# A change to a kernel

A Trainium2 kernel in Tile. Each change is traced through the code before it is run; then its result is given, and at the end why.

## The inputs

From the reference program:

~~~python
D_MODEL = 1024
BATCH = 1
SEQ = 256
DEPTH = 1
N_HEADS = 8
HEAD_DIM = 64
ATTN_WIDTH = N_HEADS * HEAD_DIM
MOBA_BLOCK = 256
MOBA_TOPK = 3
Q_CHUNK = 64
ROPE_THETA = 500000.0
ROT_DIM = HEAD_DIM // 4
CONV_GROUPS = 8
CONV_WIDTH = 512
CONV_K = 3
D_FF = 2816
FFN_CONV_K = 3
GATE_WIDTH = 2 * D_MODEL
IN_WIDTH = 3 * ATTN_WIDTH + 3 * CONV_WIDTH + GATE_WIDTH
DEEPNORM_ALPHA = (2.0 * DEPTH) ** 0.25
DEEPNORM_BETA = (8.0 * DEPTH) ** -0.25
LN_EPS = 1e-5
kernel_name = "hybrid_moba_shortconv_convffn_deepnorm"
_drawn_inputs = setup_inputs
def setup_inputs(seed: int = 0) -> dict:
    key = jax.random.key(seed)
    ks = jax.random.split(key, 16)
    f32 = jnp.float32
    nrm = lambda k, shape, s: jax.random.normal(k, shape, f32) * s
    return {
        "x": jax.random.normal(ks[0], (BATCH, SEQ, D_MODEL), f32),
        "positions": jnp.broadcast_to(jnp.arange(SEQ, dtype=jnp.int32), (BATCH, SEQ)),
        "w_in": nrm(ks[1], (DEPTH, D_MODEL, IN_WIDTH), D_MODEL ** -0.5),
        "b_gate": nrm(ks[2], (DEPTH, GATE_WIDTH), 0.1),
        "w_attn_out": nrm(ks[3], (DEPTH, ATTN_WIDTH, D_MODEL), ATTN_WIDTH ** -0.5),
        "conv_w_mix": nrm(ks[4], (DEPTH, CONV_K, CONV_WIDTH), CONV_K ** -0.5),
        "w_conv_out": nrm(ks[5], (DEPTH, CONV_WIDTH, D_MODEL), CONV_WIDTH ** -0.5),
        "w_o": nrm(ks[6], (DEPTH, D_MODEL, D_MODEL), DEEPNORM_BETA * D_MODEL ** -0.5),
        "ln1_g": 1.0 + nrm(ks[7], (DEPTH, D_MODEL), 0.02),
        "ln1_b": nrm(ks[8], (DEPTH, D_MODEL), 0.02),
        "w_up": nrm(ks[9], (DEPTH, D_MODEL, 2 * D_FF), D_MODEL ** -0.5),
        "conv_w_ffn": nrm(ks[10], (DEPTH, FFN_CONV_K, 2 * D_FF), FFN_CONV_K ** -0.5),
        "w_down": nrm(ks[11], (DEPTH, D_FF, D_MODEL), DEEPNORM_BETA * D_FF ** -0.5),
        "ln2_g": 1.0 + nrm(ks[12], (DEPTH, D_MODEL), 0.02),
        "ln2_b": nrm(ks[13], (DEPTH, D_MODEL), 0.02),
    }
def setup_inputs(seed=0):
    import zlib
    import numpy as np
    out = dict(_drawn_inputs(seed))
    spreads = {}
    factors = {'b_gate': 5.188, 'ln1_g': 2.749, 'ln1_b': 2.867, 'ln2_g': 2.891, 'ln2_b': 2.747}
    for name, (base, spread) in spreads.items():
        noise = np.random.default_rng([zlib.crc32(name.encode()), seed]).standard_normal(out[name].shape)
        drawn = base * np.exp(spread * noise) if base else spread * noise
        out[name] = __import__('jax').numpy.asarray(drawn.astype(out[name].dtype))
    for name, factor in factors.items():
        out[name] = (out[name] * factor).astype(out[name].dtype)
    return out
~~~

## The kernel

This version passes the check below. Parts that the changes do not touch are left out, as marked.

~~~python
import math
from contextlib import ExitStack
import concourse.bass as bass
import concourse.tile as tile
from concourse import mybir
from concourse._compat import with_exitstack
F32 = mybir.dt.float32
F32R = mybir.dt.float32r
BF16 = mybir.dt.bfloat16
I32 = mybir.dt.int32
AF = mybir.ActivationFunctionType
ALU = mybir.AluOpType
P = 128
S = 256
D = 1024
KT = D // P
H = 8
HD = 64
AW = 512
CW = 512
# ... lines 21 to 29 left out
TWO_PI = 6.283185307179586
PI_LO = 3.1415925
MAGIC = 12582912.0
def two_pi_parts(n, bits):
    parts, rest = [], TWO_PI
    for _ in range(n):
        e = math.floor(math.log2(rest))
        q = 2.0 ** (e - bits + 1)
        c = math.floor(rest / q) * q
        parts.append(c)
        rest -= c
# ... lines 41 to 49 stand in the diff
    for c in range(1, GROUPS):
        order.append(("u", c))
        if c in DOWN_AFTER:
            order.append(("d", DOWN_AFTER.index(c)))
    done = sum(kind == "d" for kind, _ in order)
    return order + [("d", d) for d in range(done, GROUPS)]
DOWN_AFTER = (3, 5, 7, 9)
FFN_ORDER = ffn_order()
def plan():
    chunks, units, first = [], [], {}
    def chunk(*us):
        c, off = len(chunks), 0
        chunks.append([])
        for k, n, blocks in us:
            chunks[c].append(len(units))
            units.append((c, off, k, n, blocks))
            off += k * n
        assert off <= CHUNK
    def mark(name):
        first[name] = len(units)
    def cols(w, c0):
# ... lines 71 to 85 stand in the diff
        mark(("g", pr))
        cols("w_in", OFF_G + pr * 256)
    for half in range(2):
        for nm in ("ao", "co"):
            mark((nm, half))
            chunk(*[(4, 256, [(nm, 0, 4, half * 512 + u * 256, half * 512 + u * 256 + 256)]) for u in range(2)])
    mark("wo")
    for k in range(0, 8, 2):
        rows("w_o", k)
    for kind, c in [("u", 0)] + FFN_ORDER:
        mark((kind, c))
        if kind == "d":
            rows("w_dn", 2 * c)
            continue
# ... lines 100 to 104 left out
def transfers(chunks, units):
    out, at = [], 0
# ... lines 107 to 116 left out
def layer_kernel(ctx: ExitStack, tc: tile.TileContext, x, wpack, cpack, ln1_g, ln1_b, ln2_g, ln2_b, out):
    nc = tc.nc
    cst = ctx.enter_context(tc.tile_pool(name="cst", bufs=1))
    big = ctx.enter_context(tc.tile_pool(name="big", bufs=1))
    wp = ctx.enter_context(tc.tile_pool(name="wp", bufs=1))
    tmp = ctx.enter_context(tc.tile_pool(name="tmp", bufs=1))
    psum = ctx.enter_context(tc.tile_pool(name="psum", bufs=4, space=bass.MemoryType.PSUM))
    single = ExitStack()
    ps_pool = single.enter_context(tc.tile_pool(name="ps", bufs=4, space=bass.MemoryType.PSUM))
    ctx.enter_context(tc.manual_schedule())
    def acc_bank(name):
        return psum.tile([P, 512], F32, tag="acc", name=name)
# ... lines 129 to 143 stand in the diff
            t = wp.tile([P, CHUNK], F32, tag="raw", name=f"raw{i}", bufs=RAW_BUFS)
# ... lines 145 to 152 stand in the diff
    def split_start(u):
        issue_dma(units[u]["chunk"] + RAW_BUFS - 1)
        alloc(u, "h", "wh")
        alloc(u, "l", "wl")
    def split_h(u):
        issue_dma(units[u]["chunk"] + RAW_BUFS - 1)
        alloc(u, "h", "wh")
        nc.scalar.activation(units[u]["h"], raw_of(u), AF.Copy)
    def split_l(u):
        alloc(u, "l", "wl")
        nc.vector.tensor_tensor(units[u]["l"], raw_of(u), units[u]["h"].bitcast(F32), op=ALU.subtract)
    def raw_of(u):
        un = units[u]
        k, n = un["shape"]
        return raws[un["chunk"]][:, un["off"]:un["off"] + k * n].rearrange("p (k n) -> p k n", k=k)
    def split_part(u, k0, k1, eng=None):
        un = units[u]
        hl_split(un["h"][:, k0:k1], un["l"][:, k0:k1], raw_of(u)[:, k0:k1], eng)
    def split(u, eng=None):
        if u < len(units) and units[u]["h"] is None:
            split_start(u)
            split_part(u, 0, units[u]["shape"][0], eng)
    def hl_split(h, l, src, eng=None):
        nc.scalar.activation(h, src, AF.Copy)
        (eng or nc.vector).tensor_tensor(l, src, h.bitcast(F32), op=ALU.subtract)
# ... lines 178 to 196 left out
    PCOL = [slice(0, 128), slice(128, 384)]
    neghalf = cst.tile([P, 1], F32, name="neghalf")
    nc.gpsimd.memset(neghalf, -0.5)
    neghalf2 = cst.tile([P, 1], F32, name="neghalf2")
    invf = cst.tile([P, 8], F32, name="invf")
    for i, f in enumerate(INV_FREQ):
        nc.gpsimd.memset(invf[:, i:i + 1], f)
    consts = cst.tile([P, 162], F32, name="consts")
    nc.sync.dma_start(consts, cpack)
    posi = consts[:, 160:162].bitcast(I32)
    xT = big.tile([P, KT, 2, S], F32R, tag="xT", name="xT")
    xh, xl = xT[:, :, 0], xT[:, :, 1]
    def w_ffn(tap, j):
        return consts[:, tap * 44 + j:tap * 44 + j + 1]
    def bias_gate(j):
        return consts[:, 132 + j:133 + j]
# ... lines 213 to 237 stand in the diff
        nc.tensor.matmul(o, al, bh, start=False, stop=stop)
    def unit_rows(u, k0, banks, ah, al, first, last, ts=(0, 1)):
        un = units[u]
        nk = un["shape"][0]
        for t in ts:
            for k in range(nk):
                mm3(banks[t], ah[:, k0 + k, t * P:(t + 1) * P], al[:, k0 + k, t * P:(t + 1) * P],
                    un["h"][:, k, :], un["l"][:, k, :], first and k == 0, last and k == nk - 1)
    def unit_cols(u, o, bh, bl, n0=0):
        un = units[u]
        nk = un["shape"][0]
        for k in range(nk):
            wh, wl = un["h"][:, k, n0:n0 + P], un["l"][:, k, n0:n0 + P]
            nc.tensor.matmul(o, wh, bh[:, k, :], start=k == 0, stop=False)
            nc.tensor.matmul(o, wh, bl[:, k, :], start=False, stop=False)
            nc.tensor.matmul(o, wl, bh[:, k, :], start=False, stop=k == nk - 1)
    def unit_cols_wide(u, bank, b):
        un = units[u]
        nk = un["h"].shape[1]
        for k in range(nk):
            nc.tensor.matmul(bank, un["h"][:, k, :], b[:, k].rearrange("p a s -> p (a s)"), start=k == 0, stop=False)
        for k in range(nk):
            nc.tensor.matmul(bank[:, 0:S], un["l"][:, k, :], b[:, k, 0], start=False, stop=k == nk - 1)
    LA = 4
    cur = {"u": 0}
    def ahead(u):
        for v in range(cur["u"], u + LA + 1):
            split(v)
        cur["u"] = max(cur["u"], u + LA + 1)
# ... lines 267 to 275 stand in the diff
        nc.vector.transpose(out.rearrange("p q g i -> p g q i"), rows.rearrange("p (g q j) -> p g q j", g=4, j=32))
    qk = big.tile([P, 2, 2, AW], F32, tag="rows", name="qk")
    qks = big.tile([P, 2, QUADS, 2, 4, 32], F32, tag="x", name="qks")
    qkT = big.tile([P, 2, KT, S], F32R, tag="b16", name="qkT")
    vpt = big.tile([P, 3584], F32R, tag="c16", name="vpt")
    vp = vpt[:, 0:2048].rearrange("p (t g e d) -> p t g e d", t=2, g=4, e=4)
    PT = vpt[:, 2048:3584].rearrange("p (a j n) -> p a j n", a=2, j=2)
    aT = big.tile([P, 2, 4, S], F32R, tag="d8", name="aT")
    yT = big.tile([P, 2, 4, S], F32R, tag="e8", name="yT")
    TN = {}
    def rope(t):
        xv = qk[:, t].rearrange("p a (h d) -> p (a h) d", d=HD)[:, :, 0:16].rearrange("p h (i f) -> p h i f", i=2)
        a = scratch([P, 16, 2, 8], f"ra{t}")
        b = scratch([P, 16, 2, 8], f"rb{t}")
        co = cs[:, 0, t][:, None, None, :].to_broadcast([P, 16, 2, 8])
        si = cs[:, 1, t][:, None, None, :].to_broadcast([P, 16, 2, 8])
        nc.vector.tensor_tensor(a, xv, co, op=ALU.mult)
        nc.vector.tensor_tensor(b, xv, si, op=ALU.mult)
        nc.vector.tensor_tensor(xv[:, :, 0, :], a[:, :, 0, :], b[:, :, 1, :], op=ALU.subtract)
        nc.vector.tensor_tensor(xv[:, :, 1, :], a[:, :, 1, :], b[:, :, 0, :], op=ALU.add)
    def qk_turn(t):
# ... lines 297 to 312 stand in the diff
        return qkT[:, a, 2 * n:2 * n + 2, :].rearrange("p f (b i) -> p f b i", i=32)
    def qk_high(n):
        nc.scalar.activation(qk_part(0, n), qkl(n), AF.Copy)
    def qk_low(n):
        nc.vector.tensor_tensor(qk_part(1, n), qkl(n), qk_part(0, n).bitcast(F32), op=ALU.subtract)
    SB, SM, PR = {}, {}, {}
    def scores(ps):
        for p in ps:
            SB[p] = [ps_bank(f"s{p}_{j}") for j in range(2)]
        for p in ps:
            for t in range(2):
                n = (t + 1) * P
                for a, b in ((0, 0), (0, 1), (1, 0)):
                    for j in range(2):
                        hs = slice(j * HD, (j + 1) * HD)
                        nc.tensor.matmul(SB[p][j][:, t * 256:t * 256 + n], qkT[hs, a, p, t * P:(t + 1) * P],
                                         qkT[hs, b, 4 + p, 0:n], start=a + b == 0, stop=a == 1)
    def masked(p):
        st = tmp.tile([P, 16], F32, tag="st", name=f"st{p}", bufs=4)
        sm = scratch([P, 2, 384], f"sm{p}", tag="pr", bufs=PR_BUFS)
        for t in range(2):
            for j in range(2):
                nc.vector.tensor_tensor_reduce(
                    out=sm[:, j, PCOL[t]], in0=SB[p][j][:, t * 256:t * 256 + P * (t + 1)], in1=MASK[t], scale=SCALE,
                    scalar=-3.0e38, op0=ALU.add, op1=ALU.max, accum_out=st[:, 2 * t + j:2 * t + j + 1])
        nc.vector.tensor_scalar(st[:, 4:8], st[:, 0:4], -1.0, None, op0=ALU.mult)
        SM[p] = (sm, st)
    def exps(p):
        sm, st = SM[p]
        for t in range(2):
            for j in range(2):
                i = 2 * t + j
                nc.scalar.activation(sm[:, j, PCOL[t]], sm[:, j, PCOL[t]], AF.Exp, bias=st[:, 4 + i:5 + i],
                                     accum_out=st[:, 8 + i:9 + i])
        PR[p] = (sm, st)
    def normalize(p):
        pr, st = PR[p]
        nc.vector.reciprocal(st[:, 12:16], st[:, 8:12])
# ... lines 351 to 360 stand in the diff
    def probs_write(p):
        d = turned.tile([P, QUADS, 192], F32, tag="pt", name=f"pd{p}")
# ... lines 363 to 369 stand in the diff
                              d.rearrange("(b j) q r -> j b q r", b=QUADS)[:, :, q])
        TN["pl", p] = land.rearrange("p b m i -> p m b i")
    def probs_part(a):
        return PT[:, a].rearrange("p j (m b i) -> p (j m) b i", m=3, i=32)
    def probs_high(p):
        nc.scalar.activation(probs_part(0), TN["pl", p], AF.Copy)
    def probs_low(p):
        nc.vector.tensor_tensor(probs_part(1), TN.pop(("pl", p)), probs_part(0).bitcast(F32), op=ALU.subtract)
    def attend(p):
        PR[p, "o"] = [ps_bank(f"av{p}_{j}") for j in range(2)]
        for j in range(2):
            b = PR[p, "o"][j]
            v = [vp[:, t, p, 2 * j:2 * j + 2].rearrange("p e d -> p (e d)") for t in range(2)]
            nc.tensor.matmul(b.rearrange("p (a q) -> p a q", a=2), v[0], PT[:, :, j, 0:256], start=True, stop=False)
            nc.tensor.matmul(b.rearrange("p (a q) -> p a q", a=2)[:, :, 128:256], v[1], PT[:, :, j, 256:384],
                             start=False, stop=True)
    def attend_act(p):
        PR[p, "c"] = scratch([P, 2, S], f"ac{p}")
        for j in range(2):
            hs, ls = slice(j * HD, (j + 1) * HD), slice((1 - j) * HD, (2 - j) * HD)
            nc.scalar.activation(PR[p, "c"][hs, 0], PR[p, "o"][j][hs, S:2 * S], AF.Copy)
            nc.scalar.activation(PR[p, "c"][hs, 1], PR[p, "o"][j][ls, 0:S], AF.Copy)
    def attend_dve(p):
        c = PR[p, "c"]
# ... lines 394 to 447 stand in the diff
                                 start=k == 0 and p == 0, stop=k == KT - 1 and p == 2)
    split_start(1)
    issue_dma(RAW_BUFS - 1)
    nc.vector.tensor_copy(xh[:, 0, :], raws[0][:, 0:S])
# ... lines 452 to 479 stand in the diff
        CB["h"] = [scratch([P, CW], f"ch{t}") for t in range(2)]
        for t in range(2):
            nc.scalar.activation(CB["h"][t], GB["h"][t], AF.Copy)
    def conv_z(t):
        if t == 0:
            CB["s"] = big.tile([P, 2, 2, QUADS, 4, 32], F32, tag="x", name="convs")
        z = CB["h"][t]
        nc.vector.tensor_tensor(z, GB["c"][t], z, op=ALU.mult)
        turn512(CB["s"][:, 0, t], z)
    def conv_b(t):
        turn512(CB["s"][:, 1, t], GB["b"][t])
    def conv_write(n):
        d = turned.tile([2, P, 512], F32, tag="cv", name=f"cvd{n}")
        CB["d", n] = d
        nc.sync.dma_start(d.rearrange("t p n -> p t n"), CB["s"][:, n].rearrange("p t q g i -> p t (q g i)"))
    def conv_read(n):
        if n == 0:
            CB["l"] = big.tile([P, 2, 2 * QUADS, 4, 32], F32, tag="rows", name="convl")
        dv = CB.pop(("d", n)).rearrange("t (b j) (q r) -> j (t b) q r", b=QUADS, q=QUADS)
        for q in range(QUADS):
            nc.sync.dma_start(CB["l"][32 * q:32 * q + 32, n].rearrange("j b g i -> j b (g i)"), dv[:, :, q])
# ... lines 501 to 511 stand in the diff
    def mix_low(h):
        part = [yT[:, a, 2 * h:2 * h + 2].rearrange("p g (b i) -> p g b i", i=32) for a in range(2)]
        nc.vector.tensor_tensor(part[1], CB["l"][:, 0].rearrange("p b g i -> p g b i")[:, 2 * h:2 * h + 2],
                                part[0].bitcast(F32), op=ALU.subtract)
    GB = {}
    gates = None
    def gate(j):
        nc.scalar.activation(gates[:, j % 8, j // 8, :], GB.pop(("s", j)), AF.Sigmoid, bias=bias_gate(j))
    def gate_act(j):
        GB["s", j] = scratch([P, S], f"gs{j}")
# ... lines 522 to 597 stand in the diff
        GB[j] = acc_bank(f"g{j}")
# ... lines 599 to 612 stand in the diff
        nc.gpsimd.dma_start(ln1[:, i, :], bass.AP(tensor=g.tensor, offset=g.offset, ap=[[0, P], [1, D]]))
    mT = big.tile([P, 2, KT, S], F32R, tag="c16", name="mT")
    M = {}
    def mix(i, bank):
        t = scratch([P, 2, S], f"m{i}")
        nc.vector.tensor_tensor(t, gates[:, i], bank.rearrange("p (a t) -> p a t", a=2), op=ALU.mult)
        nc.vector.tensor_tensor(t[:, 0], t[:, 0], t[:, 1], op=ALU.add)
        M[i] = t[:, 0]
    def mix_hl(i):
        hl_split(mT[:, 0, i, :], mT[:, 1, i, :], M.pop(i))
    for half in range(2):
        for e in range(2):
            ua, uc = U[("ao", half)] + e, U[("co", half)] + e
# ... lines 626 to 645 left out
    def norm_first(r, mv, ln, cs):
        nc.vector.scalar_tensor_tensor(r[:, cs], r[:, cs], mv[:, 0:1], ln[:, 0, cs], op0=ALU.subtract, op1=ALU.mult)
    x1 = big.tile([P, 2, D], F32, tag="rows", name="x1")
    x1T = big.tile([P, KT, 2, S], F32R, tag="xT", name="x1T")
    def residual(t, nh, bank, res, r, stats, piece, c0, c1):
        nc.vector.scalar_tensor_tensor(r[:, c0:c1], res[:, t, c0:c1], ALPHA, bank[:, c0 - nh * 512:c1 - nh * 512],
                                       op0=ALU.mult, op1=ALU.add)
        nc.vector.bn_stats(stats[:, piece, :], r[:, c0:c1])
    def norm1(t, r, stats):
        mv = norm_stats(r, stats, 2)
        for c in range(2):
            cc = slice(c * 512, (c + 1) * 512)
            norm_apply(x1[:, t, cc], r[:, cc], mv, ln1[:, 0, cc], ln1[:, 1, cc])
    def wo_rows(k, t, banks, nhs=(0, 1)):
        un = units[U["wo"] + k]
# ... lines 661 to 666 stand in the diff
    for k in range(8):
        for v in range(cur["u"], min(U["wo"] + k + LA + 1, U["u", 0] + 1)):
            split(v)
            cur["u"] = v + 1
        wo_rows(k, 0, banks)
        if k < 2:
            mix_hl(6 + k)
    for nh in range(2):
        residual(0, nh, banks[nh], xr, r1[0], st1[0], nh, nh * 512, nh * 512 + 512)
    norm1(0, r1[0], st1[0])
    nc.scalar.activation(neghalf2, neghalf, AF.Silu)
    banks = [acc_bank(f"o1{nh}") for nh in range(2)]
# ... lines 679 to 684 left out
    def x1_transpose(t, cs=(0, 1)):
# ... lines 686 to 700 left out
    stg = big.tile([P, 2, 2, QUADS, 4, 32], F32, tag="d8", name="stg")
    uts = big.tile([P, 2, 2 * QUADS, 4, 32], F32, tag="x", name="uts")
    UT, FF, DR, reads = {}, {}, {}, {}
    def exchange(c):
        d = turned.tile([2, P, 512], F32, tag="u", name=f"ud{c}")
        UT[c] = uts[:, c % 2]
        DR[c] = d
        TURN.dma_start(d.rearrange("t p n -> p t n"), stg[:, c % 2].rearrange("p t q g i -> p t (q g i)"))
    def collect(c):
        dv = DR.pop(c).rearrange("t (b j) (q r) -> j (t b) q r", b=QUADS, q=QUADS)
        for q in range(QUADS):
            TURN.dma_start(UT[c][32 * q:32 * q + 32].rearrange("j b g i -> j b (g i)"), dv[:, :, q])
    def unit_of(i, a):
        return UT[i // 2][:, :, 2 * a + i % 2, :]
    def conv_act(i, a):
        j = a * NP + i
# ... lines 717 to 723 stand in the diff
                                       op0=ALU.mult, op1=ALU.add)
        nc.vector.scalar_tensor_tensor(rows_of(FF["c", i][:, a]), unit_of(i, a), w_ffn(2, j), rows_of(sec[:, 0:S]),
                                       op0=ALU.mult, op1=ALU.add)
    def glu_act(i):
        FF["s", i] = scratch([P, S], f"fs{i}")
        nc.scalar.activation(FF["s", i], FF["c", i][:, 0], AF.Silu)
    def glu_dve(i):
        FF["f", i] = scratch([P, S], f"ff{i}")
        nc.gpsimd.tensor_tensor(FF["f", i], FF.pop(("s", i)), FF.pop(("c", i))[:, 1], op=ALU.mult)
    def high_act(i):
        nc.scalar.activation(f_tile(i)[:, 0, :], FF["f", i], AF.Copy)
# ... lines 735 to 740 stand in the diff
            for a in range(2):
                pending.append((at, i, 1.0, lambda i=i, a=a: conv_act(i, a), lambda i=i, a=a: conv_dve(i, a)))
            pending.append((at, i, 0.45, lambda i=i: glu_act(i), lambda i=i: glu_dve(i)))
            pending.append((at, i, 0.45, lambda i=i: high_act(i), lambda i=i: low_dve(i)))
    residual(1, 0, banks[0], xr, r1[1], st1[1], 0, 0, 512)
    x1_transpose(0)
    for k in range(4, 8):
        wo_rows(k, 1, banks, (1,))
    residual(1, 1, banks[1], xr, r1[1], st1[1], 1, 512, 1024)
    norm1(1, r1[1], st1[1])
    cur["u"] = U["u", 0] + 4
    u0 = U["u", 0]
# ... lines 753 to 775 left out
    def down(i, ts=(0, 1), nhs=(0, 1)):
        un = units[U["d", i // 2] + i % 2]
# ... lines 778 to 783 left out
    def down_part(i, bank, c):
        un = units[U["d", i // 2] + i % 2]
# ... lines 786 to 795 left out
    def slot(k, budget=1.5):
        if k in reads:
            collect(reads.pop(k))
        items = take(k, budget)
        for item in items:
# ... lines 801 to 808 left out
        for item in items:
# ... lines 810 to 863 left out
def packed(inputs):
# ... lines 865 to 868 left out
    chunks, units, _ = plan()
    rows = np.zeros((len(chunks), P, CHUNK), np.float32)
    for c, off, k, n, blocks in units:
# ... lines 872 to 895 left out
~~~

## The check

Each version is built for the chip and then run in the instruction-level simulator with its race detector on. The run must end, and the outputs must be finite and agree with the reference within bounds. A version can fail by a data race, a semaphore race, a deadlock, NaN or inf, wrong values, a read of memory that it has not written, or a refusal by the build. The simulator fills memory that was never written with NaN and refuses most reads of bytes that still belong to an earlier tile. Tile gives a tile its slot at its first write; tiles of one tag take their slots in the order in which the code first writes them, while other ready work may be reordered; a deadlock over slots is found when the kernel is built.

## Change 1, to the kernel above

~~~diff
--- before.py
+++ after.py
@@ -41,9 +41,10 @@
     parts.append(rest)
     return parts
 CHUNK = 2048
-PIECES = {0: (0, 256, 768, 1280, 1792), 1: (0, 768, 1792)}
-OFF_B, OFF_C, OFF_H, OFF_G = 3 * AW, 3 * AW + CW, 3 * AW + 2 * CW, 3 * AW + 3 * CW
+PIECES = {0: (0, 256, 768, 1280), 1: (0, 768, 1280)}
+OFF_V, OFF_B, OFF_C, OFF_H, OFF_G = 2 * AW, 3 * AW, 3 * AW + CW, 3 * AW + 2 * CW, 3 * AW + 3 * CW
 TAIL = 8
+DEBUG = True
 GROUPS = NP // 2
 def ffn_order():
     order = []
@@ -71,15 +72,13 @@
         chunk(*[(8, P, [(w, 0, 8, c0 + u * P, c0 + (u + 1) * P)]) for u in range(2)])
     def rows(w, k):
         chunk(*[(1, D, [(w, k + u, k + u + 1, 0, D)]) for u in range(2)])
-    mark("qkv")
+    mark("qk")
     for k in range(KT):
-        chunk((1, S, [("xT", k, k + 1, 0, S)]),
-              (2, 512, [("w_in", k, k + 1, 0, 1024)]),
-              (1, 512, [("w_in", k, k + 1, 1024, 1536)]))
+        chunk((1, S, [("xT", k, k + 1, 0, S)]), (2, 512, [("w_in", k, k + 1, 0, 1024)]))
     def wide(w, c0):
         for half in range(2):
             chunk(*[(2, 512, [(w, k, k + 2, c0, c0 + 512)]) for k in (4 * half, 4 * half + 2)])
-    for off in (OFF_H, OFF_C, OFF_B):
+    for off in (OFF_V, OFF_H, OFF_C, OFF_B):
         mark(off)
         wide("w_in", off)
     for pr in range(8):
@@ -129,15 +128,13 @@
     def ps_bank(name):
         return ps_pool.tile([P, 512], F32, tag="ps", name=name)
     def scratch(shape, name, bufs=None, tag="scr"):
-        return tmp.tile(shape, F32, tag=tag, name=name, bufs=bufs or 7)
-    xr = big.tile([P, 2, D], F32, tag="x", name="xr")
-    RAW_BUFS, HL_BUFS, PR_BUFS = 3, 9, 5
+        return tmp.tile(shape, F32, tag=tag, name=name, bufs=bufs or 6)
+    RAW_BUFS, HL_BUFS, PR_BUFS = 3, 9, 4
     TURN = nc.sync
     chunks, plan_units, U = plan()
     blocks = transfers(chunks, plan_units)
     units = [dict(chunk=c, off=off, shape=(k, n), h=None, l=None) for c, off, k, n, _ in plan_units]
     raws = []
-    XR_CHUNK = 20
     def issue_dma(c):
         while len(raws) <= c and len(raws) < len(chunks):
             i = len(raws)
@@ -145,8 +142,6 @@
             raws.append(t)
             for a, b, off in blocks[i]:
                 nc.sync.dma_start(t[:, a:b], wpack[off:off + P * (b - a)].rearrange("(p n) -> p n", p=P))
-            if i == XR_CHUNK:
-                nc.sync.dma_start(xr, x[0].rearrange("(t p) d -> p t d", p=P))
     def alloc(u, part, tag):
         k, n = units[u]["shape"]
         units[u][part] = wp.tile([P, k, n], F32R, tag=tag, name=f"{tag}{u}", bufs=HL_BUFS)
@@ -213,25 +208,33 @@
     def w_mix(tap, j):
         return consts[:, 148 + tap * 4 + j:149 + tap * 4 + j]
     cs = cst.tile([P, 2, 2, 8], F32, name="cs")
-    def rope_tables():
-        posf = cst.tile([P, 2], F32, name="posf")
-        nc.vector.tensor_copy(posf, posi)
-        ang = cst.tile([P, 2, 8], F32, name="ang")
-        nc.vector.tensor_tensor(ang, posf[:, :, None].to_broadcast([P, 2, 8]),
-                                invf[:, None, :].to_broadcast([P, 2, 8]), op=ALU.mult)
-        n = cst.tile([P, 2, 2, 8], F32, name="nrev")
-        r = cst.tile([P, 2, 2, 8], F32, name="rrem")
-        for f, ph in ((0, 0.25), (1, 0.0)):
-            nc.vector.tensor_scalar(n[:, f], ang, 1.0 / TWO_PI, ph, op0=ALU.mult, op1=ALU.add)
-        nc.vector.tensor_scalar(n, n, MAGIC, MAGIC, op0=ALU.add, op1=ALU.subtract)
+    RT = {}
+    def rope_tables(step):
+        if step == 0:
+            posf = cst.tile([P, 2], F32, name="posf")
+            nc.vector.tensor_copy(posf, posi)
+            RT["a"] = cst.tile([P, 2, 8], F32, name="ang")
+            nc.vector.tensor_tensor(RT["a"], posf[:, :, None].to_broadcast([P, 2, 8]),
+                                    invf[:, None, :].to_broadcast([P, 2, 8]), op=ALU.mult)
+            RT["n"] = cst.tile([P, 2, 2, 8], F32, name="nrev")
+            RT["r"] = cst.tile([P, 2, 2, 8], F32, name="rrem")
+        ang, n, r = RT["a"], RT["n"], RT["r"]
         parts = two_pi_parts(6, 4)
-        for f in range(2):
-            nc.vector.scalar_tensor_tensor(r[:, f], n[:, f], -parts[0], ang, op0=ALU.mult, op1=ALU.add)
-        for c in parts[1:]:
-            nc.vector.scalar_tensor_tensor(r, n, -c, r, op0=ALU.mult, op1=ALU.add)
-        nc.vector.tensor_scalar(r[:, 0], r[:, 0], math.pi / 2, None, op0=ALU.add)
-        nc.vector.tensor_scalar(r, r, PI_LO, -PI_LO, op0=ALU.min, op1=ALU.max)
-        nc.scalar.activation(cs, r, AF.Sin)
+        if step == 0:
+            for f, ph in ((0, 0.25), (1, 0.0)):
+                nc.vector.tensor_scalar(n[:, f], ang, 1.0 / TWO_PI, ph, op0=ALU.mult, op1=ALU.add)
+            nc.vector.tensor_scalar(n, n, MAGIC, MAGIC, op0=ALU.add, op1=ALU.subtract)
+        elif step == 1:
+            for f in range(2):
+                nc.vector.scalar_tensor_tensor(r[:, f], n[:, f], -parts[0], ang, op0=ALU.mult, op1=ALU.add)
+            for c in parts[1:3]:
+                nc.vector.scalar_tensor_tensor(r, n, -c, r, op0=ALU.mult, op1=ALU.add)
+        else:
+            for c in parts[3:]:
+                nc.vector.scalar_tensor_tensor(r, n, -c, r, op0=ALU.mult, op1=ALU.add)
+            nc.vector.tensor_scalar(r[:, 0], r[:, 0], math.pi / 2, None, op0=ALU.add)
+            nc.vector.tensor_scalar(r, r, PI_LO, -PI_LO, op0=ALU.min, op1=ALU.max)
+            nc.scalar.activation(cs, r, AF.Sin)
     def mm3(o, ah, al, bh, bl, start, stop):
         nc.tensor.matmul(o, ah, bh, start=start, stop=False)
         nc.tensor.matmul(o, ah, bl, start=False, stop=False)
@@ -267,9 +270,10 @@
     QUADS = P // 32
     turned = ctx.enter_context(tc.tile_pool(name="turned", bufs=2, space=bass.MemoryType.DRAM))
     taps = [cst.tile([P, 2, S + 1], F32, name=f"tap{r}") for r in range(2)]
-    second = tmp.tile([P, 2, S + 1], F32, tag="z", name="second", bufs=1)
-    for tap in taps + [second]:
+    second = tmp.tile([P, S + 1], F32, tag="z", name="second", bufs=1)
+    for tap in taps:
         nc.gpsimd.memset(tap[:, :, 0:1], 0.0)
+    nc.gpsimd.memset(second[:, 0:1], 0.0)
     def rows_of(x):
         return x.rearrange("p (b i) -> p b i", i=32)
     def turn512(out, rows):
@@ -297,16 +301,14 @@
         for a in range(2):
             turn512(qks[:, t, :, a], qk[:, t, a])
     def qk_write(t):
-        d = turned.tile([P, QUADS, 256], F32, tag="qk", name=f"qkd{t}")
-        TN["qk", t] = d
-        nc.sync.dma_start(d, qks[:, t].rearrange("p q a g i -> p q (a g i)"))
-    def qk_read(t):
         if t == 0:
-            TN["qkl"] = big.tile([P, 2, QUADS, KT, 32], F32, tag="rows", name="qkl")
-        land, d = TN["qkl"], TN.pop(("qk", t))
+            TN["qkd"] = turned.tile([2, P, QUADS, 256], F32, tag="qk", name="qkd", bufs=1)
+        nc.sync.dma_start(TN["qkd"][t], qks[:, t].rearrange("p q a g i -> p q (a g i)"))
+    def qk_read():
+        land = TN["qkl"] = big.tile([P, 2, QUADS, KT, 32], F32, tag="rows", name="qkl")
         for q in range(QUADS):
-            nc.sync.dma_start(land[32 * q:32 * q + 32, t].rearrange("j b f i -> j b (f i)"),
-                              d.rearrange("(b j) q r -> j b q r", b=QUADS)[:, :, q])
+            nc.sync.dma_start(land[32 * q:32 * q + 32].rearrange("j t b f i -> j (t b) (f i)"),
+                              TN["qkd"].rearrange("t (b j) q r -> j (t b) q r", b=QUADS)[:, :, q])
     def qkl(n):
         return TN["qkl"].rearrange("p t b f i -> p f (t b) i")[:, 2 * n:2 * n + 2]
     def qk_part(a, n):
@@ -351,10 +353,10 @@
         for t in range(2):
             for j in range(2):
                 i = 2 * t + j
-                nc.vector.tensor_scalar(pr[:, j, PCOL[t]], pr[:, j, PCOL[t]], st[:, 12 + i:13 + i], None, op0=ALU.mult)
+                nc.gpsimd.tensor_scalar(pr[:, j, PCOL[t]], pr[:, j, PCOL[t]], st[:, 12 + i:13 + i], None, op0=ALU.mult)
     def probs_turn(p):
-        pr = PR.pop(p)[0]
-        stg = scratch([P, QUADS, 6, 32], f"ps{p}", tag="pr", bufs=PR_BUFS)
+        pr = PR[p][0]
+        stg = scratch([P, QUADS, 6, 32], f"ps{p}", tag="ps", bufs=2)
         nc.vector.transpose(stg.rearrange("p q m i -> p m q i"),
                             pr.rearrange("p j n -> p (j n)").rearrange("p (m q i) -> p m q i", q=QUADS, i=32))
         TN["ps", p] = stg
@@ -363,7 +365,7 @@
         TN["pd", p] = d
         nc.sync.dma_start(d, TN.pop(("ps", p)).rearrange("p q m i -> p q (m i)"))
     def probs_read(p):
-        land = scratch([P, QUADS, 6, 32], f"pl{p}", tag="pr", bufs=PR_BUFS)
+        land = PR.pop(p)[0].rearrange("p j n -> p (j n)").rearrange("p (b m i) -> p b m i", b=QUADS, i=32)
         d = TN.pop(("pd", p))
         for q in range(QUADS):
             nc.sync.dma_start(land[32 * q:32 * q + 32].rearrange("j b m i -> j b (m i)"),
@@ -394,54 +396,67 @@
         for j in range(2):
             hs = slice(j * HD, (j + 1) * HD)
             nc.vector.tensor_tensor(c[hs, 0], PR[p, "o"][j][hs, 0:S], c[hs, 0], op=ALU.add)
-        nc.vector.tensor_tensor(c[:, 0], c[:, 0], c[:, 1], op=ALU.add)
+        nc.gpsimd.tensor_tensor(c[:, 0], c[:, 0], c[:, 1], op=ALU.add)
     def attend_high(p):
         nc.scalar.activation(aT[:, 0, p, :], PR[p, "c"][:, 0], AF.Copy)
     def attend_low(p):
         nc.vector.tensor_tensor(aT[:, 1, p, :], PR.pop((p, "c"))[:, 0], aT[:, 0, p, :].bitcast(F32), op=ALU.subtract)
-    after, pending = {}, []
-    QK_LATE = 6
-    def at(k, f, *a):
-        after.setdefault(k, []).append((f, a))
-    def item(k, who, cost, act, dve, *a, then=None):
-        pending.append((k, who, cost, (lambda: act(*a)) if act else None, (lambda: dve(*a)) if dve else None, then))
-    def take(k, budget):
-        out, used = [], set()
-        for it in list(pending):
-            if budget > 0 and it[0] <= k and it[1] not in used:
-                used.add(it[1])
-                out.append(it)
-                pending.remove(it)
-                budget -= it[2]
-        return out
+    tasks, ended, pending = [], {}, []
+    QK_LATE = 3
+    def task(name, needs, act=None, dve=None, cost=0.0, pe=None):
+        tasks.append((name, needs, act, dve, cost, pe))
+    def step(k, budget, ahead):
+        now, more = [], True
+        while more:
+            more = False
+            for t in list(tasks):
+                name, needs, act, dve, cost, pe = t
+                if any(n not in ended or ended[n] + lag > k for n, lag in needs):
+                    continue
+                if not pe and cost and (budget <= 0 or cost > budget + 0.3):
+                    continue
+                tasks.remove(t)
+                ended[name] = k
+                if DEBUG: print("SLOT", k, name, round(budget, 2))
+                budget -= cost
+                more = True
+                if pe:
+                    pe()
+                else:
+                    now.append(t)
+                break
+        for t in now:
+            if t[2]:
+                t[2]()
+        ahead(k)
+        for t in now:
+            if t[3]:
+                t[3]()
     def evac_rows(i, banks):
         for t in range(2):
             nc.scalar.activation(qk[:, t, i, :], banks[t], AF.Copy)
-    def evac_v(banks):
-        for t in range(2):
-            src = banks[t].rearrange("p (g e d) -> p g e d", g=4, e=2)
-            nc.scalar.activation(vp[:, t, :, 0:4:3], src, AF.Copy)
-            nc.vector.tensor_tensor(vp[:, t, :, 1:3], src, vp[:, t, :, 0:4:3].bitcast(F32), op=ALU.subtract)
-    C0 = U[OFF_H]
+    def v_high(t):
+        nc.scalar.activation(vp[:, t, :, 0:4:3], GB["v"][t].rearrange("p (g e d) -> p g e d", g=4, e=2), AF.Copy)
+    def v_low(t):
+        nc.vector.tensor_tensor(vp[:, t, :, 1:3], GB["v"][t].rearrange("p (g e d) -> p g e d", g=4, e=2),
+                                vp[:, t, :, 0:4:3].bitcast(F32), op=ALU.subtract)
+    C0 = U[OFF_V]
     def x_split(k):
         issue_dma(k + RAW_BUFS - 1)
         hl_split(xh[:, k, :], xl[:, k, :], raws[k][:, 0:S])
-    def qkv_split(k):
+    def qk_split(k):
         if k < KT:
             x_split(k)
-            u = U["qkv"] + 3 * k + 1
+            u = U["qk"] + 2 * k + 1
             if k < 3:
                 split_start(u)
                 split_part(u, 0, 1)
                 split_part(u, 1, 2)
             split(u)
-            split(u + 1)
-    def qkv_weights(k, m):
-        ua, ub = (units[U["qkv"] + 3 * k + 1 + e] for e in range(2))
-        return (ub["h"][:, 0, :], ub["l"][:, 0, :]) if m == 2 else (ua["h"][:, m, :], ua["l"][:, m, :])
-    banks = [[acc_bank(f"{m}{t}") for t in range(2)] for m in "qk"] + [[ps_bank(f"v{t}") for t in range(2)]]
-    def qkv_passes(k, m, ts, ps):
-        wh, wl = qkv_weights(k, m)
+    banks = [[acc_bank(f"{m}{t}") for t in range(2)] for m in "qk"]
+    def qk_passes(k, m, ts, ps):
+        un = units[U["qk"] + 2 * k + 1]
+        wh, wl = un["h"][:, m, :], un["l"][:, m, :]
         for t in ts:
             for p in ps:
                 nc.tensor.matmul(banks[m][t], (xl if p == 2 else xh)[:, k, t * P:(t + 1) * P], wl if p == 1 else wh,
@@ -452,28 +467,23 @@
     nc.vector.tensor_tensor(xl[:, 0, :], raws[0][:, 0:S], xh[:, 0, :].bitcast(F32), op=ALU.subtract)
     w0, wh0, wl0 = raw_of(1), units[1]["h"], units[1]["l"]
     nc.vector.tensor_copy(wh0[:, 0], w0[:, 0])
-    qkv_passes(0, 0, (0, 1), (0, 2))
+    qk_passes(0, 0, (0, 1), (0, 2))
     nc.vector.tensor_tensor(wl0[:, 0], w0[:, 0], wh0[:, 0].bitcast(F32), op=ALU.subtract)
-    qkv_passes(0, 0, (0, 1), (1,))
+    qk_passes(0, 0, (0, 1), (1,))
     split_part(1, 1, 2)
-    qkv_passes(0, 1, (0, 1), (0, 2, 1))
-    split(2)
-    qkv_passes(0, 2, (0, 1), (0, 2, 1))
-    qkv_split(1)
-    qkv_split(2)
+    qk_passes(0, 1, (0, 1), (0, 2, 1))
+    qk_split(1)
+    qk_split(2)
     for k in range(1, KT):
-        for m in range(3):
-            if k >= KT - 2 and m < 2:
+        for m in range(2):
+            if k >= KT - 2:
                 split(C0 + 2 * (k - KT + 2) + m)
-            qkv_passes(k, m, (0, 1), (0, 1, 2))
+            qk_passes(k, m, (0, 1), (0, 1, 2))
             if k == KT - 1:
-                if m < 2:
-                    evac_rows(m, banks[m])
-                else:
-                    evac_v(banks[m])
-        qkv_split(k + 2)
-        if k == 2:
-            rope_tables()
+                evac_rows(m, banks[m])
+        qk_split(k + 2)
+        if 2 <= k < 5:
+            rope_tables(k - 2)
     cur["u"] = C0 + 4
     CB = {}
     def conv_h_act():
@@ -501,11 +511,11 @@
     def mix_act(g):
         nc.scalar.activation(rows_of(taps[g % 2][:, 0, 1:S + 1]), CB["l"][:, 0, :, g], AF.Copy, scale=w_mix(0, g))
     def mix_dve(g):
-        z, sec = CB["l"][:, 0, :, g], second[:, g % 2]
+        z, sec = CB["l"][:, 0, :, g], second
         nc.vector.scalar_tensor_tensor(rows_of(sec[:, 1:S + 1]), z, w_mix(1, g), rows_of(taps[g % 2][:, 0, 0:S]),
                                        op0=ALU.mult, op1=ALU.add)
         nc.vector.scalar_tensor_tensor(z, z, w_mix(2, g), rows_of(sec[:, 0:S]), op0=ALU.mult, op1=ALU.add)
-        nc.vector.tensor_tensor(z, z, CB["l"][:, 1, :, g], op=ALU.mult)
+        nc.gpsimd.tensor_tensor(z, z, CB["l"][:, 1, :, g], op=ALU.mult)
     def mix_high(h):
         nc.scalar.activation(yT[:, 0, 2 * h:2 * h + 2].rearrange("p g (b i) -> p g b i", i=32),
                              CB["l"][:, 0].rearrange("p b g i -> p g b i")[:, 2 * h:2 * h + 2], AF.Copy)
@@ -522,76 +532,68 @@
         nc.scalar.activation(GB["s", j], GB[j][:, S:2 * S], AF.Copy)
     def gate_dve(j):
         nc.vector.tensor_tensor(GB["s", j], GB.pop(j)[:, 0:S], GB["s", j], op=ALU.add)
-    def qk_turned(k):
-        at(k + 1, qk_write, 0)
-        at(k + 1, qk_write, 1)
-        at(k + 3, qk_read, 0)
-        at(k + 3, qk_read, 1)
-        for n in (0, 2, 1, 3):
-            item(k + QK_LATE + n % 2, ("qk", n), 0.75, qk_high, qk_low, n, then=(qk_ready, n))
-    def qk_ready(k, n):
-        if n >= 2:
-            h = n - 2
-            at(k + 2 if h == 0 else max(k + 2, TN["s0"] + 3), scores, (2 * h, 2 * h + 1))
-            k = k + 2 if h == 0 else max(k + 2, TN["s0"] + 3)
-            TN["s0"] = k
-            for p in (2 * h, 2 * h + 1):
-                item(k + 1, ("p", p), 1.6, None, masked, p)
-                item(k + 2, ("p", p), 0.3, exps, None, p)
-                item(k + 3, ("p", p), 1.0, None, normalize, p)
-                item(k + 3, ("p", p), 0.9, None, probs_turn, p, then=(probs_turned, p))
-    def probs_turned(k, p):
-        at(k + 1, probs_write, p)
-        at(k + 3, probs_read, p)
-        item(max(k + 5, TN.get("att", 0) + 2), ("p", p), 0.9, probs_high, probs_low, p, then=(probs_ready, p))
-    def probs_ready(k, p):
-        TN["att"] = k + 1
-        at(k + 1, attend, p)
-        item(k + 2, ("p", p), 1.3, attend_act, attend_dve, p)
-        item(k + 2, ("p", p), 0.4, attend_high, attend_low, p)
-    def conv_z_turned(k):
-        at(k + 1, conv_write, 0)
-        at(k + 3, conv_read, 0)
-    def conv_b_turned(k):
-        at(k + 1, conv_write, 1)
-        at(k + 3, conv_read, 1)
-        for g in range(4):
-            item(k + 5, "y", 1.2, mix_act, mix_dve, g)
-        for h in range(2):
-            item(k + 5, "y", 0.7, mix_high, mix_low, h)
+    def rope_turn(t):
+        rope(t)
+        qk_turn(t)
+        qk_write(t)
+    def load_x():
+        TN["x"] = big.tile([P, 2, D], F32, tag="x", name="xr")
+        nc.sync.dma_start(TN["x"], x[0].rearrange("(t p) d -> p t d", p=P))
+    for j in range(16):
+        task(("gs", j), [(("g", j), 1)] + ([(("gs", j - 1), 0)] if j else []), lambda j=j: gate_act(j), lambda j=j: gate_dve(j), 0.35)
+        task(("gg", j), [(("gs", j), 1)] + ([(("gg", j - 1), 0)] if j else [("s1", 0)]), lambda j=j: gate(j))
     for t in range(2):
-        item(0, "rope", 0.8, None, rope, t)
-        item(0, "rope", 0.8, None, qk_turn, t, then=(qk_turned,) if t else None)
-    item(4, "h", 0.1, conv_h_act, None)
+        task(("v", t), [("gv", 1)], lambda t=t: v_high(t), lambda t=t: v_low(t), 0.7)
+        task(("rope", t), [("start", t)], None, lambda t=t: rope_turn(t), 1.8)
+    task("qkr", [(("rope", 1), 2)], pe=qk_read)
+    for n in (0, 2, 1, 3):
+        task(("qk", n), [("qkr", QK_LATE)], lambda n=n: qk_high(n), lambda n=n: qk_low(n), 0.75)
+    task("s0", [(("qk", 0), 2), (("qk", 2), 2), (("v", 0), 1), (("v", 1), 1)], pe=lambda: scores((0, 1)))
+    task("s1", [(("qk", 1), 2), (("qk", 3), 2), (("m", 0), 1), (("m", 1), 1)], pe=lambda: scores((2, 3)))
+    for p in range(4):
+        task(("m", p), [(f"s{p // 2}", 1)], None, lambda p=p: masked(p), 1.5)
+        task(("e", p), [(("m", p), 1)], lambda p=p: exps(p), None, 0.2)
+        task(("n", p), [(("e", p), 1)], None, lambda p=p: normalize(p), 0.2)
+        task(("pt", p), [(("n", p), 2)], None, lambda p=p: probs_turn(p), 0.9)
+        task(("pw", p), [(("pt", p), 1)], pe=lambda p=p: probs_write(p))
+        task(("pr", p), [(("pw", p), 2)], pe=lambda p=p: probs_read(p))
+        task(("ph", p), [(("pr", p), 2)] + ([(("at", p - 1), 0)] if p else []), lambda p=p: probs_high(p), lambda p=p: probs_low(p), 0.9)
+        task(("at", p), [(("ph", p), 1), (("m", p % 2 + 2), 1)] + ([(("ad", p - 2), 1)] if p > 1 else []), pe=lambda p=p: attend(p))
+        task(("ad", p), [(("at", p), 1)], lambda p=p: attend_act(p), lambda p=p: attend_dve(p), 0.9)
+        task(("ah", p), [(("ad", p), 1)], lambda p=p: attend_high(p), lambda p=p: attend_low(p), 0.4)
+    task("ch", [("gh", 1)], conv_h_act, None, 0.1)
     for t in range(2):
-        item(8, "z", 1.4, None, conv_z, t, then=(conv_z_turned,) if t else None)
+        task(("z", t), [("gc", 1), ("ch", 1)], None, lambda t=t: conv_z(t), 1.3)
+    task("zw", [(("z", 1), 1)], pe=lambda: conv_write(0))
+    task("zr", [("zw", 2), (("qk", 0), 0), (("qk", 1), 0), (("qk", 2), 0), (("qk", 3), 0)], pe=lambda: conv_read(0))
     for t in range(2):
-        item(12, "b", 0.7, None, conv_b, t, then=(conv_b_turned,) if t else None)
+        task(("b", t), [("gb", 1), (("z", 1), 0)], None, lambda t=t: conv_b(t), 0.7)
+    task("bw", [(("b", 1), 1)], pe=lambda: conv_write(1))
+    task("br", [("bw", 2), ("zr", 0)], pe=lambda: conv_read(1))
+    task("x", [("br", 1)], pe=load_x)
+    for g in range(4):
+        task(("y", g), [("br", 2)], lambda g=g: mix_act(g), lambda g=g: mix_dve(g), 0.9)
+    for h in range(2):
+        task(("yh", h), [(("y", 2 * h), 1), (("y", 2 * h + 1), 1)], lambda h=h: mix_high(h), lambda h=h: mix_low(h), 0.7)
     done = {"h": cur["u"] - C0, "l": cur["u"] - C0}
-    def mid_slot(k, budget=1.6):
-        for f, a in after.pop(k, []):
-            f(*a)
-        items = take(k, budget)
-        for it in items:
-            if it[3]:
-                it[3]()
+    def mid_ahead(k):
         while done["h"] < min(k + LA + 2, MID):
             split_h(C0 + done["h"])
             done["h"] += 1
         while done["l"] < min(k + LA + 1, MID):
             split_l(C0 + done["l"])
             done["l"] += 1
-        for it in items:
-            if it[4]:
-                it[4]()
-            if it[5]:
-                it[5][0](k, *it[5][1:])
+    def mid_slot(k, budget=1.5):
+        step(k, budget, mid_ahead)
+    ended["start"] = 0
     MID = U[("ao", 0)] + 4 - C0
-    for nm, off in (("h", OFF_H), ("c", OFF_C), ("b", OFF_B)):
-        GB[nm] = [acc_bank(f"{nm}{t}") for t in range(2)]
+    for nm, off in (("v", OFF_V), ("h", OFF_H), ("c", OFF_C), ("b", OFF_B)):
+        GB[nm] = [(ps_bank if nm == "v" else acc_bank)(f"{nm}{t}") for t in range(2)]
         for c in range(4):
             u = U[off] + c
             unit_rows(u, 2 * c, GB[nm], xh, xl, c == 0, c == 3)
+            if c == 3:
+                ended["g" + nm] = u - C0
             mid_slot(u - C0)
     for j in range(16):
         u = U[("g", 0)] + j
@@ -599,14 +601,13 @@
         unit_cols_wide(u, GB[j], xT)
         if j == 0:
             gates = big.tile([P, 8, 2, S], F32, tag="b16", name="gates")
-        pending.insert(0, (u - C0 + 1, "gs", 0.35, lambda j=j: gate_act(j), lambda j=j: gate_dve(j), None))
-        pending.insert(1, (u - C0 + 2, "g", 0.0, lambda j=j: gate(j), None, None))
+        ended["g", j] = u - C0
         mid_slot(u - C0)
     k = U[("ao", 0)] - C0
-    while pending or after:
+    while tasks:
         mid_slot(k)
         k += 1
-    assert not after, after
+        assert k < 60, [t[0] for t in tasks]
     cur["u"] = C0 + MID
     ln1 = big.tile([P, 2, D], F32, tag="d8", name="ln1")
     for i, g in enumerate((ln1_g, ln1_b)):
@@ -661,6 +662,7 @@
         for nh in nhs:
             mm3(banks[nh], mT[:, 0, k, t * P:(t + 1) * P], mT[:, 1, k, t * P:(t + 1) * P],
                 un["h"][:, 0, nh * 512:(nh + 1) * 512], un["l"][:, 0, nh * 512:(nh + 1) * 512], k == 0, k == 7)
+    xr = TN["x"]
     r1 = [xr[:, t] for t in range(2)]
     st1 = [tmp.tile([P, 4, 6], F32, tag="stats", name=f"stats{t}", bufs=2) for t in range(2)]
     banks = [acc_bank(f"o0{nh}") for nh in range(2)]
@@ -717,7 +719,7 @@
         nc.scalar.activation(rows_of(taps[i % 2][:, a, 1:S + 1]), unit_of(i, a), AF.Copy, scale=w_ffn(0, j))
     def conv_dve(i, a):
         j = a * NP + i
-        first, sec = taps[i % 2][:, a], second[:, a]
+        first, sec = taps[i % 2][:, a], second
         if a == 0:
             FF["c", i] = scratch([P, 2, S], f"fc{i}", tag="pr", bufs=PR_BUFS)
         nc.vector.scalar_tensor_tensor(rows_of(sec[:, 1:S + 1]), unit_of(i, a), w_ffn(1, j), rows_of(first[:, 0:S]),
@@ -735,6 +737,15 @@
     def low_dve(i):
         ft = f_tile(i)
         nc.vector.tensor_tensor(ft[:, 1, :], FF.pop(("f", i)), ft[:, 0, :].bitcast(F32), op=ALU.subtract)
+    def take(k, budget):
+        out, used = [], set()
+        for item in list(pending):
+            if budget > 0 and item[0] <= k and item[1] not in used:
+                used.add(item[1])
+                out.append(item)
+                pending.remove(item)
+                budget -= item[2]
+        return out
     def release(c, at):
         for e in range(2):
             i = 2 * c + e
~~~

### Trace

1. Hunks in order.
   - `PIECES` ends at 1280, and `OFF_V`, `DEBUG` are added.
   - `plan()`: eight chunks of 256+1024 columns. V becomes a wide section before H, C, B.
   - `scratch` default 7→6 and `PR_BUFS` 5→4. The early `xr` and its DMA are removed.
   - `rope_tables` is cut into three steps.
   - `second` becomes `[P, S + 1]`.
   - `qk_write`/`qk_read` share one DRAM tile, `bufs=1`.
   - `normalize`, an add in `attend_dve` and a multiply in `mix_dve` move to gpsimd. `probs_turn` gets tag `ps` with 2 bufs, and `probs_read` lands in the old `pr` tile.
   - `at/item/take` are replaced by `task/step`, and V evacuation is split.
   - The task graph replaces the callbacks. V banks come from `ps`; H, C, B and the gates from `acc`.
   - `xr = TN["x"]` is set later, and `take` moves down.

2. Plan. Each qk chunk holds units of 256 and 1024 columns, 1280 in all, matching the last entry of `PIECES`. Two units per chunk gives `U["qk"] + 2 * k + 1`, which `qk_split` and `qk_passes` both use. V has two chunks of two units, so `C0 = U[OFF_V]` and slots 0..3 are V, 4..7 H, 8..11 C, 12..15 B, 16..31 gates. `transfers` is left out, so its use of `PIECES` cannot be checked.

3. Space. The `pr` tag gives back 3072 bytes, `scr` 2048, and `second` 2*257*4 − 257*4 = 1028. The new `ps` tag takes 2*3072 = 6144. Before padding the net is −4 bytes per partition, and with tiles padded to 32 bytes it is 0, so the space balance closes.

4. Rope. Steps 0, 1, 2 run after k = 2, 3, 4. `parts[1:3]` then `parts[3:]` covers `parts[1:]` in order. `cs` is written before `rope` in slot 0. Closed.

5. gpsimd operands. `pr`, `st`, `c` and `CB["l"]` are all SBUF. The PSUM operand in `attend_dve` stays on `nc.vector`. The Trainium skill's PSUM page bars only PSUM operands from GpSimd, so as to memory space these are legal.

6. Are `x` and `rows` reused too early? The `x` order is qks, convs, xr, uts. `load_x` needs `br`, which is after `conv_write(1)`, the last reader of convs. A `pe` task runs at once while the `act`/`dve` parts of the same slot come later. A lag of 0 in `zr` on `("qk", n)` is therefore dangerous if both fall in one slot, so the schedule has to be run by hand.

7. `step` by hand, with budget 1.5 and a task that has a cost admitted if budget > 0 and its cost ≤ budget + 0.3.
   - k=0: `("rope", 0)`, cost 1.8 against 1.5 + 0.3. In doubles the sum rounds to the same value as 1.8, so it is admitted. k=1: `("rope", 1)`.
   - k=3: `qkr`. k=4: both `v` tasks (gv ended at 3).
   - k=6: `qk` 0 and 2. k=7: `qk` 1 and 3. `zr` cannot share these slots, since `z` needs gc, which ends at 11. Step 6 closes.
   - k=8: `s0` and `ch`. k=9: `m0` (1.5). k=10: `e0`, then `m1` (1.5 ≤ 1.6).
   - k=11: `s1`, `n0`, `e1`. `z` needs gc with lag 1, so 12 is its earliest slot.

8. Does `z` run at 12 or soon after? It stands after every `p` task in the list, and each admission restarts the scan from the front.
   - k=12: `n1` leaves 1.3; `m2` costs 1.5 ≤ 1.6 and leaves −0.2. No `z`.
   - k=13: `pt0` leaves 0.6, `e2` leaves 0.4. `z0` costs 1.3 > 0.7. No.
   - k=14: `pt1` and `n2` leave 0.4. No.
   - k=15: `m3` leaves 0. No.
   - k=16: `pt2` and `e3` leave 0.4. No.
   - k=17: `("gs", 0)` leaves 1.15, `n3` 0.95. 1.3 > 1.25. No.
   - k=18: `gs1` and `ph0` leave 0.25. No.
   - Later slots carry a gate plus `ph`, `ad`, `ah` or `pt3`. The first admission is about k=26, where only a gate precedes it (1.3 ≤ 1.45). `b` needs `("z", 1)`, so it comes about k=29.

9. PSUM tag `acc`, `bufs=4`. The q and k banks are evacuated by `evac_rows`. Then h0, h1, c0, c1 take the four slots. `conv_h_act` at k=8 frees h0 and h1, and b0, b1 take them at k=12. At k=16 the code runs `GB[j] = acc_bank(f"g{j}")` with j=0, and `unit_cols_wide` writes it. Who has freed a slot by then? c0 and c1 are read by `conv_z`, b0 and b1 by `conv_b`. By step 8 neither has been issued. All four slots are held.

10. Can the wait resolve later? The first g0 matmul waits for the release of a C bank, which needs `nc.vector.tensor_tensor(z, GB["c"][t], z, op=ALU.mult)`, issued near k=26. At k=17 `gate_dve(0)` is issued on the same Vector queue: `nc.vector.tensor_tensor(GB["s", j], GB.pop(j)[:, 0:S], ...)`. It reads g0 and so waits for the matmul. The Trainium skill's PSUM page states that the VectorE queue is strict FIFO, so `conv_z` stands behind `gate_dve(0)`. The cycle is: g0 matmul → `conv_z` → `gate_dve(0)` → g0 matmul. The B banks give no way out, as `conv_b` comes later still. `tc.manual_schedule()` is entered, so the issue order is the code's order.

11. Did the old code guard this? It also had a budget, but its z items were admitted while `budget > 0`, whatever their cost, and came before the gates in `pending`. The new rule `cost > budget + 0.3` starves a 1.3 task behind small ones, and no `needs` entry ties a gate's bank to `("z", 1)` or `("b", 1)`.

12. The `ps` banks: v0, v1 end at k=4. `s0` takes four, and `s1` waits for `m0`, `m1`. `at0` comes after `m2` and `at1` after `m3`; `at2`, `at3` come after `ad0`, `ad1`. These close.

13. `probs_read` reuses `pr` after `probs_turn` has read it, and dependency tracking orders the DMA. `PR.pop(p)` leaves the keys `(p, "o")` and `(p, "c")` intact. `second` serves both halves, with Vector writes and reads in order and semaphores from the tracked tile. Column 0 is set once and never rewritten. In `scr`, ch0 and ch1 stay held from k=8 to k=26 while six slots turn, a second possible tightness but not needed for the verdict.

14. Weighing. No earlier value, space or operand fault was found. The slot cycle over `acc` does not depend on timing: g0 is written at slot 16, while the four holders are read only after `gate_dve(0)` on the Vector queue. Deadlock is the forecast, likely found when the kernel is built.

Verdict before the run: it deadlocks (chance of passing: 4 in 100).

### Result

The version deadlocked.

~~~text
DeadlockException: Deadlock detected!
Tile g0_819 (needed by I-820, InstMatmult from kernel.py::261) is waiting for a slot of tag 'acc' of pool 'psum' (bufs=4); all of that tag's slots are held by b0_713, b1_714, c0_556, c1_557.
Tile raw22_946 (needed by I-947, InstDMACopy from kernel.py::144) is waiting for a slot of tag 'raw' of pool 'wp' (bufs=3); all of that tag's slots are held by raw19_759, raw20_806, raw21_876.
If the tiles on a line above must be live at the same time, raise bufs= for their tag or give some of them another tag.
  line 903, in kernel: with tile.TileContext(nc) as tc:
~~~

## Trying a fix

Steps 8 to 10 found this fault: `g0_819` waits at slot 16 for tag `acc`, whose 4 slots `c0_556`, `c1_557`, `b0_713` and `b1_714` hold. The tasks `z` and `b` must precede the gates. `raw22_946` is likely the same stall on tag `raw`.

~~~diff
--- before.py
+++ after.py
@@ -540,4 +540,8 @@
         TN["x"] = big.tile([P, 2, D], F32, tag="x", name="xr")
         nc.sync.dma_start(TN["x"], x[0].rearrange("(t p) d -> p t d", p=P))
+    for t in range(2):
+        task(("z", t), [("gc", 1), ("ch", 1), (("m", 3), 0)], None, lambda t=t: conv_z(t), 1.3)
+    for t in range(2):
+        task(("b", t), [("gb", 1), (("z", 1), 0)], None, lambda t=t: conv_b(t), 0.7)
     for j in range(16):
         task(("gs", j), [(("g", j), 1)] + ([(("gs", j - 1), 0)] if j else []), lambda j=j: gate_act(j), lambda j=j: gate_dve(j), 0.35)
@@ -553,4 +557,5 @@
     for p in range(4):
         task(("m", p), [(f"s{p // 2}", 1)], None, lambda p=p: masked(p), 1.5)
+    for p in range(4):
         task(("e", p), [(("m", p), 1)], lambda p=p: exps(p), None, 0.2)
         task(("n", p), [(("e", p), 1)], None, lambda p=p: normalize(p), 0.2)
@@ -563,10 +568,6 @@
         task(("ah", p), [(("ad", p), 1)], lambda p=p: attend_high(p), lambda p=p: attend_low(p), 0.4)
     task("ch", [("gh", 1)], conv_h_act, None, 0.1)
-    for t in range(2):
-        task(("z", t), [("gc", 1), ("ch", 1)], None, lambda t=t: conv_z(t), 1.3)
     task("zw", [(("z", 1), 1)], pe=lambda: conv_write(0))
     task("zr", [("zw", 2), (("qk", 0), 0), (("qk", 1), 0), (("qk", 2), 0), (("qk", 3), 0)], pe=lambda: conv_read(0))
-    for t in range(2):
-        task(("b", t), [("gb", 1), (("z", 1), 0)], None, lambda t=t: conv_b(t), 0.7)
     task("bw", [(("b", 1), 1)], pe=lambda: conv_write(1))
     task("br", [("bw", 2), ("zr", 0)], pe=lambda: conv_read(1))
~~~

By the budget rule `m2` and `m3` run at slots 12 and 13, `z` at 14 and 15, both `b` at 16. `g0` and `g1` then find the C banks free, `g2` and `g3` the B banks, and `g4` the bank that `gs0` reads at 17. `pr0` stands before `pw2` at slot 20. No tile is added. What remains is a second fault in the FFN, where `scr` has 6 slots, or in left-out lines. Chance of passing: 77 in 100.

The patched version passed the check.

The build no longer finds the slot cycle, and the simulator run passes; the patched version was not run on a chip. The patch cures the fault, but the slots are a recount, since the `SLOT` lines that `DEBUG` makes the code print are not shown, and no hunk was tested alone. The edge `(("m", 3), 0)` is not part of the cycle and gives up `z` at slot 12. "must precede the gates" is stricter than the rule: on Vector, of these readers only `conv_z(0)` must be issued before `gate_dve(0)`, since a later gate can take the bank that an earlier gate has left; list place is one way to get that. A `needs` entry on `gs` alone was not tried; it would not hold back `attend_dve`, which also waits for a matmul that TensorE runs behind the first gate matmuls.

## Why change 1 failed

The deciding rule is in the code: `psum` has `bufs=4` for the tag, and list order together with `cost > budget + 0.3` sets the slot in which a bank's reader is issued. That VectorE's queue is FIFO is in the Trainium skill's PSUM page. Before the change, the z items were listed ahead of the probability items and were admitted while any budget was left.

On a chip. The build stops while the instructions are being ordered, so no program exists and nothing reaches a chip.

The trace in hindsight. The forecast was right, by the right cause: step 8 counted when `z0` comes, and steps 9 and 10 named the holders that the message prints. Step 11 is false: it says the old z items "came before the gates in `pending`". The old code had `pending.insert(0, ...)`, so gates went to the front. The protection was that z items were listed before the probability items, which were appended later, were due from slot 8, and were admitted on `budget > 0`. Step 13's doubt about ch0 and ch1 is no second fault shown by the message; by recount the patched version holds them only to slots 14 and 15. That step's end slot is also off by one for ch1: by the recount of step 8, `z1` is admitted at slot 27, so ch1 is held to 27. Step 2 left `transfers` open as unprinted; the patched version uses it unchanged and passes.

To carry over. When a budgeted list scheduler replaces fixed slots, simulate the admission slot of each task that frees a slot of a full tag, with its cost and list position, and check that it is issued ahead of everything on its own queue that waits, directly or through another queue, for the next tile of that tag.
